# A change to a kernel

A Trainium2 kernel in Tile. Each change is traced through the code before it is run; then its result is given, and at the end why.

## The inputs

From the reference program:

~~~python
D_MODEL = 1024
BATCH = 1
SEQ = 256
DEPTH = 2
GRID_W = 64
CTX_LEN = 256
N_BRANCH = 4
BRANCH_W = 512
LRU_W = 512
LRU_BLOCKS = 8
LRU_BW = LRU_W // LRU_BLOCKS
LRU_CONV = 4
LRU_C = 8.0
GQA_HQ = 8
GQA_HKV = 2
GQA_DH = 64
WINDOW = 128
ATT_BLOCK = 128
MLA_H = 8
MLA_RQ = 384
MLA_RKV = 256
MLA_DN = 64
MLA_DR = 32
MLA_DV = 64
RET_H = 4
RET_DK = 128
RET_DV = 128
RET_CHUNK = 128
FF = 2816
ROPE_BASE = 10000.0
LN_EPS = 1e-5
MASK_VALUE = -1e30
DN_ALPHA = (2 * DEPTH) ** 0.25
DN_BETA = (8 * DEPTH) ** -0.25
IN_SIZES = (LRU_W, LRU_W, GQA_HQ * GQA_DH, GQA_HKV * GQA_DH, GQA_HKV * GQA_DH, MLA_RQ, MLA_RKV, MLA_DR, RET_H * RET_DK, RET_H * RET_DK, RET_H * RET_DV, RET_H * RET_DV, N_BRANCH * D_MODEL)
IN_COLS = sum(IN_SIZES)
kernel_name = 'hybrid_gated_parallel_diffusion_block'
~~~

The reference program's inputs, by name, type and shape:

~~~text
x: float32 [1, 256, 1024]
c: float32 [1, 1024]
ctx: float32 [1, 256, 1024]
c_ctx: float32 [1024]
w_mod: float32 [2, 1024, 9216]
b_mod: float32 [2, 9216]
ln_g: float32 [2, 3, 1024]
ln_b: float32 [2, 3, 1024]
ffn_w_in: float32 [2, 2, 1024, 5632]
ffn_w_out: float32 [2, 2, 2816, 1024]
w_in: float32 [2, 1024, 8608]
lru_conv_w: float32 [2, 4, 512]
lru_conv_b: float32 [2, 512]
lru_w_a: float32 [2, 2, 8, 64, 64]
lru_b_a: float32 [2, 2, 512]
lru_w_x: float32 [2, 2, 8, 64, 64]
lru_b_x: float32 [2, 2, 512]
lru_lambda: float32 [2, 2, 512]
gqa_sink: float32 [2, 8]
mla_q_norm: float32 [2, 384]
mla_kv_norm: float32 [2, 256]
mla_w_uq: float32 [2, 384, 768]
mla_w_ukv: float32 [2, 256, 1024]
ret_decay: float32 [2, 2, 4]
ret_gn_g: float32 [2, 512]
w_branch: float32 [2, 4, 512, 1024]
w_out: float32 [2, 1024, 1024]
~~~

## The kernel

This version passes the check below. Parts that the changes do not touch are left out, as marked.

~~~python
from contextlib import ExitStack
import numpy as np
import concourse.bass as bass
import concourse.tile as tile
from concourse import mybir
from concourse._compat import with_exitstack
# ... lines 7 to 12 stand in the diff
PSUM = bass.MemoryType.PSUM
D = 1024
KD = 8
L = 256
T = 512
DEPTH = 2
FF = 2816
KF = FF // 128
EPS = 1e-5
ALPHA = (2 * DEPTH) ** 0.25
LAT = slice(0, L)
CTX = slice(L, T)
OFF = {}
# ... lines 26 to 32 left out
for _n, _s in (("b_mod", 72), ("ln_g", 24), ("ln_b", 24), ("conv_w", 16), ("conv_b", 4), ("b_a", 8), ("b_x", 8),
# ... lines 34 to 44 left out
def host_constants():
    t = np.arange(L)
    rows, cols = (t // 64).astype(np.float32), (t % 64).astype(np.float32)
    def rope(dim):
# ... lines 49 to 53 left out
        for p in range(128):
            w = p % dim
            pos = rows if w < da else cols
            part = (w % da) // nf
# ... lines 58 to 65 left out
    put("ident", np.eye(128))
    perm = np.zeros((128, 128))
    perm[np.arange(128) ^ 32, np.arange(128)] = 1.0
    put("perm", perm)
    i = np.arange(128)
    m = np.zeros((128, 2, 128))
    m[:, 0, :] = np.where(128 + i[None, :] - i[:, None] <= 128, 0.0, -1e30)
    m[:, 1, :] = np.where(128 + i[:, None] - i[None, :] <= 128, 0.0, -1e30)
    put("maskb", m.reshape(128, 256))
# ... lines 75 to 77 left out
        put(name + "sin", sn)
    d = np.zeros((128, 4, 2, L), np.float32)
    j = np.arange(128)[:, None]
    q = np.arange(L)[None, :]
    for kt in range(2):
        key = kt * 128 + j
        d[:, 0, kt] = np.maximum(q - key, 0)
        d[:, 1, kt] = np.maximum(key - q, 0)
# ... lines 86 to 98 stand in the diff
    def dump(self, key, ap):
        if key in self.dbg:
            self.nc.gpsimd.dma_start(out=self.dbg[key], in_=ap)
    def pool(self, name, bufs, **kw):
        return self.ctx.enter_context(self.tc.tile_pool(name=name, bufs=bufs, **kw))
    def tmp(self, n=T):
        t = self.p_g.tile([128, T], F32, tag="tmp", bufs=5, name=self.name("tmp"))
        return t[:, :n] if n != T else t
    def lu(self):
        return self.p_g.tile([128, T], F32, tag="lu", bufs=2, name=self.name("lu"))
    def sa(self, n):
        t = self.p_tmp.tile([128, T], F32, tag="sa", bufs=3, name=self.name("sa"))
        return t[:, :n] if n != T else t
    def ht(self, s=0):
        return self.p_tmp.tile([128, L], F32, tag=f"h{s}", bufs=5, name=self.name("ht"))
    def acc(self):
        return self.ps.tile([128, T], F32, tag="acc", bufs=4, name=self.name("acc"))
    def ps_s(self):
        return self.ps.tile([128, T], F32, tag="s", bufs=2, name=self.name("pss"))
    def ps_t(self):
        return self.ps.tile([128, T], F32, tag="t", bufs=2, name=self.name("pst"))
    def load_w(self, src, view, splits=None):
# ... lines 121 to 123 left out
        raw = self.p_w.tile([128, 1024], F32, tag="raw", bufs=self.raw_bufs, name=self.name("raw"))
        nc.sync.dma_start(out=raw[:, :n].rearrange("p (a b) -> p a b", b=b), in_=src)
        hi = self.p_w.tile([128, 1024], F32R, tag="hi", bufs=self.hi_bufs, name=self.name("hi"))
        lo = self.p_w.tile([128, 1024], F32R, tag="lo", bufs=self.hi_bufs, name=self.name("lo"))
# ... lines 128 to 135 left out
    def load_cols(self, w, k0, nk, c0, nc_):
        src = w[k0 * 128:(k0 + nk) * 128, c0:c0 + nc_].rearrange("(k p) c -> p k c", p=128)
        hi, lo = self.load_w(src, (nk, nc_))
        return (hi[:, :nk * nc_].rearrange("p (k c) -> p k c", c=nc_),
                lo[:, :nk * nc_].rearrange("p (k c) -> p k c", c=nc_))
    def mm3(self, out, wh, wl, xh, xl, start, stop):
        mm = self.nc.tensor.matmul
        mm(out, wh, xh, start=start, stop=False)
        mm(out, wh, xl, start=False, stop=False)
        mm(out, wl, xh, start=False, stop=stop)
    def gemm_cols(self, w, kt, c0, ncols, xh, xl, tok, evac, first=False, last=False):
        nb = (ncols + 127) // 128
        both = tok.stop == T
        halves = [(0, LAT), (1, CTX)]
        b0 = 0
        while b0 < nb:
            wide = 1 if last and both and kt > 8 and nb - b0 <= 2 else 2
            cw = min(128 * wide, ncols - b0 * 128)
            ku = 4 if wide == 2 else 8
            blocks = [(i, min(128, cw - i * 128)) for i in range((cw + 127) // 128)]
            staged = both and ((first and b0 == 0) or (last and b0 + wide >= nb))
            accs = [self.acc() for _ in blocks]
            accs2 = [self.acc() for _ in blocks] if staged and last else accs
            units = []
            for k0 in range(0, kt, ku):
                nk = min(ku, kt - k0)
                hi, lo = self.load_cols(w, k0, nk, c0 + b0 * 128, cw)
                units += [(k0 + k, hi[:, k], lo[:, k]) for k in range(nk)]
                if not staged:
                    for (i, m), a in zip(blocks, accs):
                        for kk, h, lw in units[-nk:]:
                            sl = slice(i * 128, i * 128 + m)
                            self.mm3(a[:m, tok], h[:, sl], lw[:, sl], xh[kk][:, tok], xl[kk][:, tok],
                                     kk == 0, kk == kt - 1)
                self.pump()
            if staged:
                for s, sl_t in halves:
                    for (i, m), a in zip(blocks, accs2 if s else accs):
                        for kk, h, lw in units:
                            sl = slice(i * 128, i * 128 + m)
                            self.mm3(a[:m, sl_t], h[:, sl], lw[:, sl], xh[kk][:, sl_t], xl[kk][:, sl_t],
                                     kk == 0, kk == kt - 1)
                        if last:
                            evac(b0 + i, a, (s,))
                if not last:
                    for (i, m), a in zip(blocks, accs):
                        evac(b0 + i, a, (0, 1))
            else:
                for (i, m), a in zip(blocks, accs):
                    evac(b0 + i, a, (0, 1) if both else (0,))
            b0 += wide
# ... lines 187 to 195 left out
        for _ in range(3):
# ... lines 197 to 200 left out
    def setup(self):
        nc = self.nc
        self.raw_bufs, self.hi_bufs = 3, 4
        self.p_c = self.pool("consts", 1)
        self.p_x = self.pool("x", 1)
        self.p_w = self.pool("w", 3)
        self.p_tmp = self.pool("tmp", 5)
        self.ps = self.pool("ps", 2, space=PSUM)
        c = self.p_c.tile([128, 128], F32, name="ident")
        nc.gpsimd.dma_start(out=c, in_=self.ins["cc"][:, 0:128])
        self.ident = c
        self.pp = []
        for l in range(DEPTH):
            t = self.p_c.tile([128, NPP], F32, name=f"pp{l}")
            nc.gpsimd.dma_start(out=t, in_=self.ins["pp"][l])
            self.pp.append({k: t[:, o:o + s] for k, (o, s) in PP.items()})
        onesd = self.p_c.tile([128, 128], F32, name="onesd")
        nc.vector.memset(onesd, 1.0 / D)
        self.onesd = onesd
        self.Rall = self.p_x.tile([128, KD, T], F32, name="R")
        self.R = [self.Rall[:, d] for d in range(KD)]
        self.xh = [self.p_x.tile([128, T], F32R, name=f"xh{d}") for d in range(KD)]
# ... lines 223 to 233 stand in the diff
        ab, z, u, u2, p = sm("ab"), sm("z"), sm("u"), sm("u2"), sm("p")
        nc.vector.tensor_scalar(out=ab, in0=x, scalar1=-1.0, scalar2=None, op0=ALU.mult)
        nc.vector.tensor_tensor(out=ab, in0=ab, in1=x, op=ALU.min)
        nc.scalar.activation(out=z, in_=ab, func=AF.Exp)
        nc.vector.tensor_scalar(out=u, in0=z, scalar1=2.0, scalar2=None, op0=ALU.add)
        nc.vector.reciprocal(out=u, in_=u)
        nc.vector.tensor_tensor(out=u, in0=u, in1=z, op=ALU.mult)
        nc.vector.tensor_tensor(out=u2, in0=u, in1=u, op=ALU.mult)
        nc.vector.memset(p, 2.0 / 17)
        for k in (15, 13, 11, 9, 7, 5, 3, 1):
            nc.vector.tensor_tensor(out=p, in0=p, in1=u2, op=ALU.mult)
            nc.vector.tensor_scalar(out=p, in0=p, scalar1=2.0 / k, scalar2=None, op0=ALU.add)
        nc.vector.tensor_tensor(out=p, in0=p, in1=u, op=ALU.mult)
        nc.vector.tensor_scalar(out=out, in0=x, scalar1=-1.0, scalar2=0.0, op0=ALU.mult, op1=ALU.max)
        nc.vector.tensor_tensor(out=out, in0=out, in1=p, op=ALU.add)
    def small(self, n, nm):
        return self.p_c.tile([128, n], F32, name=self.name(nm))
    def derived(self):
        nc = self.nc
        self.dv = []
        for l in range(DEPTH):
            pp = self.pp[l]
            x = self.small(16, "spx")
            nc.vector.tensor_copy(out=x[:, 0:8], in_=pp["lam"])
            nc.vector.tensor_copy(out=x[:, 8:16], in_=pp["dec"])
            sp = self.small(16, "sp")
            self.softplus_neg(sp, x, 16)
            c2 = self.small(8, "c2")
            nc.vector.tensor_scalar(out=c2, in0=sp[:, 0:8], scalar1=-2.0, scalar2=None, op0=ALU.mult)
            c4 = self.small(8, "c4")
            nc.vector.tensor_scalar(out=c4, in0=sp[:, 0:8], scalar1=-4.0, scalar2=None, op0=ALU.mult)
            lg = self.small(8, "lg")
            nc.vector.tensor_scalar(out=lg, in0=sp[:, 8:16], scalar1=-1.0, scalar2=None, op0=ALU.mult)
            hba = self.small(16, "hb")
            nc.vector.tensor_scalar(out=hba[:, 0:8], in0=pp["b_a"], scalar1=0.5, scalar2=None, op0=ALU.mult)
            nc.vector.tensor_scalar(out=hba[:, 8:16], in0=pp["b_x"], scalar1=0.5, scalar2=None, op0=ALU.mult)
            gn = self.small(4, "gnh")
            nc.vector.tensor_scalar(out=gn, in0=pp["gn"], scalar1=0.5, scalar2=None, op0=ALU.mult)
# ... lines 272 to 307 stand in the diff
        if self.modq is not None:
            for _ in self.modq:
                pass
        self.modq = None
    def gate_scalar(self, l, k, f):
        g = self.p_c.tile([128, KD, 2], F32, name=self.name("g"))
        self.nc.vector.tensor_scalar(out=g, in0=self.mod[l][:, k], scalar1=f, scalar2=None, op0=ALU.mult)
        return g
    def affine(self, l, ks, kb, lnl=None, lni=None):
        nc = self.nc
        A = self.p_c.tile([128, KD, 2], F32, name=self.name("A"))
        nc.vector.tensor_scalar(out=A, in0=self.mod[l][:, ks], scalar1=1.0, scalar2=None, op0=ALU.add)
        if lnl is None:
            return A, self.mod[l][:, kb]
        B = self.p_c.tile([128, KD, 2], F32, name=self.name("B"))
        g = self.pp[lnl]["ln_g"][:, lni * 8:(lni + 1) * 8].rearrange("p (d i) -> p d i", i=1).to_broadcast([128, KD, 2])
        b = self.pp[lnl]["ln_b"][:, lni * 8:(lni + 1) * 8].rearrange("p (d i) -> p d i", i=1).to_broadcast([128, KD, 2])
        nc.vector.tensor_tensor(out=B, in0=A, in1=b, op=ALU.mult)
        nc.vector.tensor_tensor(out=B, in0=B, in1=self.mod[l][:, kb], op=ALU.add)
        nc.vector.tensor_tensor(out=A, in0=A, in1=g, op=ALU.mult)
        return A, B
    def modulate(self, d, n, AB, s):
        A, B = AB
        tok = slice(s * L, s * L + L)
        h = self.ht(s)
        self.nc.scalar.activation(out=h, in_=n[:, tok], func=AF.Identity, scale=A[:, d, s:s + 1], bias=B[:, d, s:s + 1])
        self.split(h, self.xh[d][:, tok], self.xl[d][:, tok])
    def residual(self, d, acc, G, streams):
        for s in streams:
            sl = slice(s * L, s * L + L)
            self.nc.vector.scalar_tensor_tensor(out=self.R[d][:, sl], in0=acc[:, sl], scalar=G[:, d, s:s + 1],
                                                in1=self.R[d][:, sl], op0=ALU.mult, op1=ALU.add)
    def ln_begin(self):
        self.ln = {}
# ... lines 342 to 349 stand in the diff
            if d == 0:
                nc.scalar.activation(out=st["sq"][:, tok], in_=r, func=AF.Square)
                nc.gpsimd.tensor_copy(out=st["sr"][:, tok], in_=r)
                continue
            sq = self.ht(s)
            nc.scalar.activation(out=sq, in_=r, func=AF.Square)
            if d < KD - 1:
                nc.gpsimd.tensor_tensor(out=st["sq"][:, tok], in0=st["sq"][:, tok], in1=sq, op=ALU.add)
                nc.gpsimd.tensor_tensor(out=st["sr"][:, tok], in0=st["sr"][:, tok], in1=r, op=ALU.add)
            else:
                ps = self.ps_s()
                st[s] = pm, pq = ps[:, 0:L], ps[:, L:T]
                nc.tensor.matmul(pm, self.onesd, st["sr"][:, tok], start=True, stop=False)
                nc.tensor.matmul(pm, self.onesd, r, start=False, stop=True)
                nc.tensor.matmul(pq, self.onesd, st["sq"][:, tok], start=True, stop=False)
                nc.tensor.matmul(pq, self.onesd, sq, start=False, stop=True)
    def ln_end(self, s, AB, gb, out=None):
        nc, st = self.nc, self.ln
        g, b = gb
        tok = slice(s * L, s * L + L)
        pm, pq = st[s]
        new = lambda: self.ht(s)
        v = new()
        nc.scalar.activation(out=v, in_=pm, func=AF.Square)
        nc.vector.scalar_tensor_tensor(out=v, in0=pq, scalar=EPS, in1=v, op0=ALU.add, op1=ALU.subtract)
        rs = self.rsqrt(v, new)
        for d in range(KD):
            r = self.R[d][:, tok]
# ... lines 378 to 380 left out
            if out is None:
                A, B = AB
                nc.gpsimd.tensor_scalar(out=r, in0=t, scalar1=g[:, d:d + 1], scalar2=b[:, d:d + 1],
                                        op0=ALU.mult, op1=ALU.add)
                h = new()
                nc.scalar.activation(out=h, in_=t, func=AF.Identity, scale=A[:, d, s:s + 1], bias=B[:, d, s:s + 1])
                self.split(h, self.xh[d][:, tok], self.xl[d][:, tok])
            else:
                nc.vector.tensor_scalar(out=r, in0=t, scalar1=g[:, d:d + 1], scalar2=b[:, d:d + 1],
                                        op0=ALU.mult, op1=ALU.add)
                nc.sync.dma_start(out=out[d * 128:(d + 1) * 128, :], in_=r)
    def ln_scalars(self, l, i, f):
        g = self.small(KD, "lng")
        b = self.small(KD, "lnb")
# ... lines 395 to 409 stand in the diff
                    s = self.sa(n)
# ... lines 411 to 421 stand in the diff
                self.residual(d, a, G, ss)
                self.ln_add(d, ss)
# ... lines 424 to 429 stand in the diff
        nc = self.nc
        self.l = l
        self.both = l < DEPTH - 1
        self.streams = (0, 1) if self.both else (0,)
        self.tq = slice(0, T if self.both else L)
        self.g_bufs = 20
        with self.tc.tile_pool(name=self.name("mix"), bufs=1) as self.p_g:
            c = self.p_g.tile([128, NCC - 128], F32, name=self.name("cc"))
            nc.gpsimd.dma_start(out=c, in_=self.ins["cc"][:, 128:])
            self.cst = {k: c[:, o - 128:o - 128 + s] for k, (o, s) in CC.items() if k != "ident"}
            self.ones = self.p_g.tile([128, 128], F32, name=self.name("ones"))
            self.nc.vector.memset(self.ones, 1.0)
            self.onesh = self.p_g.tile([128, 128], F32, name=self.name("onesh"))
            self.nc.vector.memset(self.onesh, 1.0 / 128)
            self.win = self.ins["w_in"][l]
            n = self.tq.stop
            xd = [self.p_d.tile([128, n], F32, name=self.name("xd")) for _ in range(KD)]
            for d in range(KD):
                self.nc.gpsimd.dma_start(out=xd[d], in_=self.R[d][:, self.tq])
            self.M = self.R
            self.merged = False
            self.gqa_in()
            self.lru_in()
            out_b = self.gqa()
# ... lines 454 to 459 stand in the diff
            out_d = self.ret()
            self.merge(2, out_c)
            self.merge(3, out_d)
            self.finish(xd, after)
# ... lines 464 to 469 stand in the diff
            self.split(self.M[d][:, tq], mh[d][:, tq], ml[d][:, tq])
            self.nc.gpsimd.dma_start(out=self.R[d][:, tq], in_=xd[d])
        G = self.gate_scalar(l, 5, 0.5)
        self.ln_begin()
        def ev(d, a, ss):
            self.residual(d, a, G, ss)
            self.ln_add(d, ss)
            if d == KD - 1:
                after(ss[0])
        self.gemm_cols(self.ins["w_out"][l], KD, 0, D, mh, ml, tq, ev, last=True)
    def proj(self, name, ncols, tok, evac, off=0, first=False):
        self.gemm_cols(self.win, KD, OFF[name] + off, ncols, self.xh, self.xl, tok, evac, first=first)
    def lru_in(self):
        self.lab = "lru_in"
        nc = self.nc
        pp = self.pp[self.l]
        self.xa = [None] * 4
        def ev(c, a, _s):
            x = self.g()
            self.xa[c] = x
            w = lambda j: pp["conv_w"][:, c * 4 + j:c * 4 + j + 1]
            nc.scalar.activation(out=x, in_=a, func=AF.Identity, scale=w(2), bias=pp["conv_b"][:, c:c + 1])
            a2 = a.rearrange("p (s t) -> p s t", s=2)
            x2 = x.rearrange("p (s t) -> p s t", s=2)
            for j, sh in ((0, -2), (1, -1), (3, 1)):
                o = slice(max(0, -sh), L - max(0, sh))
                i = slice(max(0, sh), L - max(0, -sh))
                nc.vector.scalar_tensor_tensor(out=x2[:, :, o], in0=a2[:, :, i], scalar=w(j), in1=x2[:, :, o],
                                               op0=ALU.mult, op1=ALU.add)
        self.proj("ax", 512, slice(0, T), ev)
    def lru(self):
# ... lines 501 to 523 stand in the diff
                nc.vector.tensor_scalar(out=rc, in0=e, scalar1=0.5, scalar2=0.5, op0=ALU.mult, op1=ALU.add)
                nc.vector.scalar_tensor_tensor(out=e, in0=t, scalar=-1.0, in1=rc, op0=ALU.add, op1=ALU.mult)
                nc.vector.scalar_tensor_tensor(out=rc, in0=e, scalar=2.0, in1=rc, op0=ALU.add, op1=ALU.mult)
                rcs.append(rc)
            nc.scalar.activation(out=t4, in_=t4, func=AF.Sqrt, scale=-1.0)
            for i in range(4):
                c, d = 2 * cp + i // 2, i % 2
                ix = d * 4 + c
# ... lines 532 to 538 stand in the diff
                nc.vector.tensor_tensor(out=u, in0=u, in1=s, op=ALU.mult)
                nc.vector.tensor_scalar(out=rc, in0=rc, scalar1=2.0, scalar2=-1.0, op0=ALU.mult, op1=ALU.add)
                rv = slice(None) if d == 0 else slice(None, None, -1)
                cx, lt = (lambda z: z[:, 1][:, rv]), (lambda z: z[:, 0][:, rv])
                end = L - 1 if d == 0 else 0
                nc.vector.tensor_tensor_scan(out=cx(s), data0=cx(rc), data1=cx(u), initial=0.0,
                                             op0=ALU.mult, op1=ALU.add)
                nc.vector.tensor_tensor_scan(out=lt(s), data0=lt(rc), data1=lt(u), initial=s[:, 1, end:end + 1],
                                             op0=ALU.mult, op1=ALU.add)
                if d == 1:
                    m = len(self.streams)
                    nc.gpsimd.tensor_tensor(out=half(x)[:, 0:m], in0=t4[:, 2 * i - 2:2 * i - 2 + m], in1=s[:, 0:m],
                                            op=ALU.add)
    def lru_out(self):
# ... lines 553 to 555 left out
        def ev(c, a, _s):
            y = self.tmp(tq.stop)
            nc.scalar.activation(out=y, in_=a[:, tq], func=AF.Gelu_apprx_tanh)
            nc.gpsimd.tensor_tensor(out=self.xa[c][:, tq], in0=self.xa[c][:, tq], in1=y, op=ALU.mult)
        self.proj("ay", 512, tq, ev)
    def rope_shuffle(self, x, kind, nf, rows=slice(0, 128)):
        nc = self.nc
        t, u = self.ht(0), self.ht(1)
        xl = x[:, LAT]
# ... lines 565 to 568 left out
    def rope_perm(self, x):
# ... lines 570 to 572 left out
        xl = x[:, LAT]
# ... lines 574 to 577 left out
    def attend(self, scores, nk, scale, PT, j, nq, sink=None, mask=None):
# ... lines 579 to 584 left out
        st = self.p_tmp.tile([128, 8], F32, tag="st", bufs=8, name=self.name("st"))
# ... lines 586 to 601 left out
        pt = self.ps_t()
# ... lines 603 to 613 left out
    def heads(self, qk, V, scale, out, sinks=None, window=False):
        nc = self.nc
        for s in self.streams:
            kts = [0, 1, 2, 3] if s == 0 else [2, 3]
            PTs = []
            for h in range(2):
                q, k = qk(h)
                PT = self.p_g.tile([128, 4, 256], F32, tag="PT", bufs=2, name=self.name("PT"))
# ... lines 622 to 633 left out
    def gqa_in(self):
# ... lines 635 to 656 left out
        pt = self.ps_t()
# ... lines 658 to 662 left out
    def gqa(self):
        self.lab = "gqa"
        outs = []
        pp, dv = self.pp[self.l], self.dv[self.l]
# ... lines 667 to 681 left out
    def rms_norm(self, raw, gam, tok):
# ... lines 683 to 685 left out
        for i, x in enumerate(raw):
            sq = self.tmp(n)
# ... lines 688 to 690 left out
        hi, lo = [], []
# ... lines 692 to 699 left out
    def mla_in(self):
# ... lines 701 to 704 left out
        def ev(lst, tok):
            def f(i, a, _s):
                t = self.g()
                nc.scalar.copy(out=t[:, tok], in_=a[:, tok])
                lst.append(t)
            return f
        self.proj("ckv", 256, full, ev(ckv, full))
        src = self.win[:, OFF["ckr"]:OFF["ckr"] + 32].rearrange("(k p) c -> p k c", p=128)
# ... lines 713 to 715 left out
        hi, lo = self.load_w(src, (8, 32), sp)
# ... lines 717 to 724 left out
        pp = self.pp[self.l]
        self.ckv = self.rms_norm(ckv, pp["kvn"], full)
        self.cq = self.rms_norm(cq, pp["qn"], tq)
    def mla(self):
# ... lines 729 to 733 left out
        for grp in range(2):
# ... lines 735 to 742 left out
            hi, lo = self.load_w(wkv, (2, 512), sp)
            ch, cl = self.ckv
            kh = []
            for pr in range(2):
                a = self.acc()
                for k in range(2):
                    sl = slice(k * 512 + pr * 128, k * 512 + pr * 128 + 128)
                    self.mm3(a, hi[:, sl], lo[:, sl], ch[k], cl[k], k == 0, k == 1)
                ev, od = self.g(), self.g()
# ... lines 752 to 759 left out
            for t in range(4):
                a = self.acc()[:, 0:256]
                ts_ = slice(t * 128, t * 128 + 128)
                for k in range(2):
                    sl = slice(k * 512 + 256, k * 512 + 512)
# ... lines 765 to 770 left out
            for k0, nk in ((0, 2), (2, 1)):
# ... lines 772 to 780 left out
                hi, lo = self.load_w(wq, (nk, 384), sp)
                for b in range(3):
                    for k in range(nk):
                        sl = slice(k * 384 + b * 128, k * 384 + b * 128 + 128)
                        kk = k0 + k
# ... lines 786 to 790 left out
            for pr in range(2):
                a = qa[pr]
                ev, od = self.g(), self.g()
# ... lines 794 to 816 left out
    def ret_heads(self, hp, dd):
# ... lines 818 to 822 left out
        def ev(lst, tok):
            def f(i, a, _s):
                t = self.g()
                nc.scalar.copy(out=t[:, tok], in_=a[:, tok])
                self.rope_perm(t)
                lst[i] = t
            return f
# ... lines 830 to 832 left out
        accs = [self.acc()[:, 0:256] for _ in range(4)]
        for k0 in (0, 4):
            hi, lo = self.load_cols(self.win, k0, 4, OFF["dv"] + hp * 256, 256)
            for t in range(4):
                ts_ = slice(t * 128, t * 128 + 128)
                for k in range(4):
                    kk = k0 + k
# ... lines 840 to 852 left out
        for i in range(2):
# ... lines 854 to 867 left out
                S = self.p_g.tile([128, 4, 256], F32, tag="PT", bufs=2, name=self.name("SW"))
# ... lines 869 to 882 left out
            sq = self.tmp(n)
# ... lines 884 to 898 left out
    def merge(self, k, br):
# ... lines 900 to 903 left out
        bh = [self.p_g.tile([128, T], F32R, tag="br", bufs=8, name=self.name("bh")) for _ in range(4)]
        bl = [self.p_g.tile([128, T], F32R, tag="br", bufs=8, name=self.name("bl")) for _ in range(4)]
        for i in range(4):
            self.split(br[i][:, tq], bh[i][:, tq], bl[i][:, tq])
        first = not self.merged
        self.merged = True
        tg = {}
        for dp in range(4):
# ... lines 912 to 915 left out
            def ev_p(i, a, _s):
                d = 2 * dp + i
                if first:
                    nc.vector.scalar_tensor_tensor(out=self.M[d][:, tq], in0=tg[i], scalar=1.0, in1=a[:, tq],
                                                   op0=ALU.add, op1=ALU.mult)
                else:
                    nc.vector.scalar_tensor_tensor(out=tg[i], in0=tg[i], scalar=1.0, in1=a[:, tq],
                                                   op0=ALU.add, op1=ALU.mult)
                    nc.gpsimd.tensor_tensor(out=self.M[d][:, tq], in0=self.M[d][:, tq], in1=tg[i], op=ALU.add)
            self.proj("gt", 256, tq, ev_g, off=k * D + dp * 256)
            self.gemm_cols(self.ins["w_branch"][self.l, k], 4, dp * 256, 256, bh, bl, tq, ev_p)
# ... lines 927 to 960 stand in the diff
@with_exitstack
def block(ctx: ExitStack, tc: tile.TileContext, ins, out, dbg=None):
    Kernel(ctx, tc, ins, out, dbg).run()
def layout(inputs):
    a = {k: np.asarray(v) for k, v in inputs.items()}
    f = np.ascontiguousarray
    cc, dd = host_constants()
    col = lambda v: v.reshape(-1, 128).T
    pp = []
    for l in range(DEPTH):
        parts = [col(a["b_mod"][l]), col(a["ln_g"][l]), col(a["ln_b"][l]),
                 a["lru_conv_w"][l].reshape(4, 4, 128).transpose(2, 1, 0).reshape(128, 16), col(a["lru_conv_b"][l]),
                 col(a["lru_b_a"][l]), col(a["lru_b_x"][l]), col(a["lru_lambda"][l]), col(a["mla_q_norm"][l]),
                 col(a["mla_kv_norm"][l]), col(a["ret_gn_g"][l]),
                 np.broadcast_to(a["gqa_sink"][l], (128, 8)),
                 np.broadcast_to(a["ret_decay"][l].reshape(8), (128, 8))]
        pp.append(np.concatenate(parts, axis=1))
    gates = np.zeros((DEPTH, 128, 4, 2, 2, 128), np.float32)
    for i, nm in enumerate(("lru_w_a", "lru_w_x")):
        w = a[nm].reshape(DEPTH, 2, 4, 2, 64, 64)
        for h in range(2):
# ... lines 982 to 990 stand in the diff
    from concourse.bass_utils import run_bass_kernel_spmd
    nc = bacc.Bacc("TRN2", target_bir_lowering=False, num_devices=1)
    arrays, aps = {}, {}
    for name, arr in layout(inputs).items():
        arrays[f"in_{name}"] = arr
        aps[name] = nc.dram_tensor(f"in_{name}", arr.shape, mybir.dt.from_np(arr.dtype), kind="ExternalInput").ap()
    out = nc.dram_tensor("out_0", (D, L), F32, kind="ExternalOutput").ap()
# ... lines 998 to 1000 left out
    return np.ascontiguousarray(r.results[0]["out_0"].T)[None]
~~~

## The check

Each version is built for the chip and then run in the instruction-level simulator with its race detector on. The run must end, and the outputs must be finite and agree with the reference within bounds. A version can fail by a data race, a semaphore race, a deadlock, NaN or inf, wrong values, a read of memory that it has not written, or a refusal by the build. The simulator fills memory that was never written with NaN and refuses most reads of bytes that still belong to an earlier tile. Tile gives a tile its slot at its first write; tiles of one tag take their slots in the order in which the code first writes them, while other ready work may be reordered; a deadlock over slots is found when the kernel is built.

## Change 1, to the kernel above

~~~diff
--- before.py
+++ after.py
@@ -7,6 +7,7 @@
 F32 = mybir.dt.float32
 F32R = mybir.dt.float32r
 I32 = mybir.dt.int32
+BF16 = mybir.dt.bfloat16
 AF = mybir.ActivationFunctionType
 ALU = mybir.AluOpType
 AX = mybir.AxisListType
@@ -86,13 +87,20 @@
         d[:, 2, kt] = L + q - key
         d[:, 3, kt] = L - q + key
     return c, d.reshape(128, 4, T)
+CHUNKS = {
+    (0, 0): [(0, 2, 2), (0, 4, 2), (0, 3, 2)],
+    (0, "mix"): [(0, 5, 2), (0, 7, 2), (0, 6, 2)],
+    (0, 1): [(0, 8, 2), (1, 1, 2), (1, 0, 2), (1, 2, 2)],
+    (1, 0): [(1, 4, 2), (1, 3, 2), (1, 5, 1), (1, 7, 1), (1, 6, 1), (1, 8, 1)],
+    (1, 1): [],
+}
 class Kernel:
     def __init__(self, ctx, tc, ins, out, dbg=None):
         self.ctx, self.tc, self.nc, self.ins, self.out = ctx, tc, tc.nc, ins, out
         self.dbg = dbg or {}
         self.uid = 0
         self.lab = ""
-        self.modq, self.every, self.tick = None, 1, 0
+        self.modq, self.rate, self.due = None, 0.0, 0.0
     def name(self, s):
         self.uid += 1
         return f"{self.lab}.{s}_{self.uid}"
@@ -223,11 +231,15 @@
         self.xl = [self.p_x.tile([128, T], F32R, name=f"xl{d}") for d in range(KD)]
         self.p_d = self.pool("spill", 1, space=bass.MemoryType.DRAM)
         self.mod = [self.p_c.tile([128, 9, KD, 2], F32, name=f"mod{l}") for l in range(DEPTH)]
-        ct = self.p_c.tile([128, KD, 2], F32, name="ct")
-        nc.gpsimd.dma_start(out=ct, in_=self.ins["cT"])
-        self.s32 = self.p_c.tile([128, KD, 32], F32, name="s32")
-        nc.vector.memset(self.s32, 0.0)
-        nc.scalar.activation(out=self.s32[:, :, 0:2], in_=ct, func=AF.Silu)
+        self.sel = self.p_c.tile([128, 2], F32, name="sel")
+        nc.vector.tensor_reduce(out=self.sel, in_=self.ident.rearrange("p (c i) -> p i c", i=32)[:, 0:2], axis=AX.X,
+                                op=ALU.add)
+    def broadcast_source(self, row):
+        nc = self.nc
+        nc.gpsimd.dma_start(out=row, in_=self.ins["cR"])
+        nc.scalar.activation(out=row, in_=row, func=AF.Silu)
+        self.sd = self.p_d.tile([16, 128], F32, name="sd")
+        nc.gpsimd.dma_start(out=self.sd, in_=row)
     def softplus_neg(self, out, x, n):
         nc = self.nc
         sm = lambda nm: self.p_c.tile([128, n], F32, name=self.name(nm))
@@ -272,36 +284,61 @@
             ns = self.small(8, "nsink")
             nc.vector.tensor_scalar(out=ns, in0=pp["sink"], scalar1=-1.0, scalar2=None, op0=ALU.mult)
             self.dv.append({"c2": c2, "c4": c4, "lg": lg, "hba": hba[:, 0:8], "hbx": hba[:, 8:16], "gn": gn, "nsink": ns})
-    def mod_steps(self, l, k):
+    def first_mod(self, j, pool, tags):
         nc = self.nc
         acc = self.ps_t()
-        for kk in range(KD):
-            raw = self.p_w.tile([128, 1024], F32, tag="raw", bufs=self.raw_bufs, name=self.name("mraw"))
-            nc.sync.dma_start(out=raw, in_=self.ins["w_mod"][l, kk * 128:(kk + 1) * 128, k * D:(k + 1) * D])
+        for u in range(2):
+            raw = pool.tile([128, 1024], F32, tag=tags[(2 * j + u) % len(tags)], bufs=1, name=self.name("wp"))
+            nc.sync.dma_start(out=raw, in_=self.ins["w_mod0"][j, u])
             for c in range(4):
-                nc.tensor.matmul(acc[32 * c:32 * c + 32, 0:256], self.s32[:, kk, :], raw[:, 256 * c:256 * c + 256],
-                                 start=kk == 0, stop=kk == KD - 1, tile_position=(0, 32 * c))
-            if kk < KD - 1:
-                yield
+                nc.tensor.matmul(acc[32 * c:32 * c + 32, 0:256], self.s32[:, 4 * u + c, :], raw[:, 256 * c:256 * c + 256],
+                                 start=u == 0, stop=u == 1, tile_position=(0, 32 * c))
+        nc.gpsimd.dma_start(out=self.R[j], in_=self.ins["xT"][j * 128:(j + 1) * 128, :])
         row = self.ht()
         nc.vector.tensor_copy(out=row, in_=acc[:, 0:256])
         pt = self.ps_t()
-        for j in range(2):
-            nc.tensor.transpose(pt[:, j * 128:(j + 1) * 128], row[:, j * 128:(j + 1) * 128], self.ident)
-        for j in range(2):
-            src = pt[:, j * 128:(j + 1) * 128].rearrange("p (c i) -> p c i", i=32)[:, :, 0:2]
-            b = self.pp[l]["b_mod"][:, k * 8:(k + 1) * 8].rearrange("p (c j) -> p c j", j=2)[:, :, j:j + 1]
-            dst = self.mod[l][:, k].rearrange("p (c j) i -> p c j i", j=2)[:, :, j, :]
-            nc.vector.tensor_tensor(out=dst, in0=src, in1=b.to_broadcast([128, 4, 2]), op=ALU.add)
-        yield
-    def mod_queue(self, chunks, every):
-        def steps():
-            for c in chunks:
-                yield from self.mod_steps(*c)
-        self.modq, self.every, self.tick = steps(), every, 0
+        for i in range(2):
+            nc.tensor.matmul(pt[:, 2 * i:2 * i + 2], row[:, i * 128:(i + 1) * 128], self.sel, start=True, stop=True)
+        A, B = self.AB0
+        b = lambda k: self.pp[0]["b_mod"][:, k * 8 + j:k * 8 + j + 1].to_broadcast([128, 2])
+        nc.vector.scalar_tensor_tensor(out=A[:, j], in0=pt[:, 0:2], scalar=1.0, in1=b(1), op0=ALU.add, op1=ALU.add)
+        nc.vector.tensor_tensor(out=B[:, j], in0=pt[:, 2:4], in1=b(0), op=ALU.add)
+        for s in range(2):
+            self.modulate(j, self.R[j], self.AB0, s)
+        nc.gpsimd.tensor_scalar(out=self.R[j], in0=self.R[j], scalar1=ALPHA, scalar2=None, op0=ALU.mult)
+    def mod_steps(self, chunks):
+        nc = self.nc
+        part = self.p_c.tile([128, 9, KD, 2], F32, tag="part", bufs=1, name=self.name("part"))
+        for half in range(2):
+            sb = self.p_tmp.tile([128, 1024], F32, tag="ss", bufs=1, name=self.name("sb"))
+            sb = sb.rearrange("p (i k) -> p i k", i=2)
+            src = self.sd.rearrange("(i a) b -> i (a b)", i=2)[:, half * T:half * T + T]
+            nc.sync.dma_start(out=sb, in_=src.partition_broadcast(128))
+            for n, (l, k, ns) in enumerate(chunks):
+                for d in range(0, KD, 2):
+                    raw = self.p_w.tile([128, 1024], F32, tag="raw", bufs=self.raw_bufs, name=self.name("mraw"))
+                    raw = raw.rearrange("p (d k) -> p d k", d=2)
+                    r0 = k * D + d * 128
+                    nc.sync.dma_start(out=raw, in_=self.ins["w_modT"][l, r0:r0 + 256, half * T:half * T + T].rearrange(
+                        "(d p) k -> p d k", p=128))
+                    for e in range(2):
+                        for i in range(ns):
+                            junk = self.ht(i).bitcast(BF16)
+                            dst = (part if half else self.mod[l])[:, k, d + e, i:i + 1]
+                            nc.vector.scalar_tensor_tensor(out=junk, in0=raw[:, e], scalar=1.0, in1=sb[:, i],
+                                                           op0=ALU.mult, op1=ALU.mult, accum_out=dst)
+                    if half and d == KD - 2:
+                        m = self.mod[l][:, k, :, 0:ns]
+                        b = self.pp[l]["b_mod"][:, k * 8:(k + 1) * 8].rearrange("p (d i) -> p d i", i=1)
+                        nc.vector.tensor_tensor(out=m, in0=m, in1=part[:, k, :, 0:ns], op=ALU.add)
+                        nc.vector.tensor_tensor(out=m, in0=m, in1=b.to_broadcast([128, KD, ns]), op=ALU.add)
+                    yield
+    def mod_queue(self, chunks, units):
+        self.modq, self.rate, self.due = self.mod_steps(chunks), 8 * len(chunks) / units, 0.0
     def pump(self):
-        self.tick += 1
-        if self.modq is not None and self.tick % self.every == 0:
+        self.due += self.rate
+        while self.modq is not None and self.due >= 1.0:
+            self.due -= 1.0
             if next(self.modq, 1) == 1:
                 self.modq = None
     def mod_drain(self):
@@ -342,8 +379,8 @@
     def ln_add(self, d, streams):
         nc, st = self.nc, self.ln
         if d == 0:
-            st["sq"] = self.p_tmp.tile([128, T], F32, tag="ssq", bufs=1, name=self.name("ssq"))
-            st["sr"] = self.p_tmp.tile([128, T], F32, tag="ssr", bufs=1, name=self.name("ssr"))
+            ss = self.p_tmp.tile([128, 1024], F32, tag="ss", bufs=1, name=self.name("ss"))
+            st["sq"], st["sr"] = ss[:, 0:T], ss[:, T:2 * T]
         for s in streams:
             tok = slice(s * L, s * L + L)
             r = self.R[d][:, tok]
@@ -395,15 +432,19 @@
         self.nc.vector.tensor_scalar(out=g, in0=self.pp[l]["ln_g"][:, i * 8:(i + 1) * 8], scalar1=f, scalar2=None, op0=ALU.mult)
         self.nc.vector.tensor_scalar(out=b, in0=self.pp[l]["ln_b"][:, i * 8:(i + 1) * 8], scalar1=f, scalar2=None, op0=ALU.mult)
         return g, b
-    def ffn(self, l, f, gate, streams, after):
+    def ffn(self, l, f, gate, streams, after, chunks):
         self.lab = f"ffn{l}{f}"
         nc = self.nc
         tok = slice(0, T if len(streams) == 2 else L)
         n = tok.stop
         w1, w2 = self.ins["ffn_w_in"][l, f], self.ins["ffn_w_out"][l, f]
         with self.tc.tile_pool(name=self.name("ffn"), bufs=1) as ph:
-            hh = [ph.tile([128, T], F32R, name=self.name("hh")) for _ in range(KF)]
-            hl = [ph.tile([128, T], F32R, name=self.name("hl")) for _ in range(KF)]
+            pre = {}
+            if (l, f) == (0, 0):
+                pre = self.prologue(ph, w1)
+            if chunks:
+                self.mod_queue(chunks, 4 * (KF // 2) - len(pre) * 2)
+            hh, hl = [], []
             for jp in range(KF // 2):
                 sa = {}
                 def ev_a(i, a, _s):
@@ -411,11 +452,21 @@
                     nc.scalar.activation(out=s, in_=a[:, tok], func=AF.Silu)
                     sa[i] = s
                 def ev_b(i, a, _s):
+                    if i == 0:
+                        for lst, nm in ((hh, "hh"), (hl, "hl")):
+                            t = ph.tile([128, 2, T], F32R, tag=f"{nm}{jp}", bufs=1, name=self.name(nm))
+                            lst.extend([t[:, 0], t[:, 1]])
                     j = jp * 2 + i
                     nc.vector.tensor_tensor(out=sa[i], in0=sa[i], in1=a[:, tok], op=ALU.mult)
                     self.split(sa[i], hh[j][:, tok], hl[j][:, tok])
-                self.gemm_cols(w1, KD, jp * 256, 256, self.xh, self.xl, tok, ev_a, first=jp == 0)
-                self.gemm_cols(w1, KD, FF + jp * 256, 256, self.xh, self.xl, tok, ev_b, first=jp == 0)
+                for c0, ev in ((0, ev_a), (FF, ev_b)):
+                    c0 += jp * 256
+                    if c0 in pre:
+                        for i, a in enumerate(pre[c0]):
+                            ev(i, a, (0, 1))
+                    else:
+                        self.gemm_cols(w1, KD, c0, 256, self.xh, self.xl, tok, ev, first=jp == 0)
+            self.mod_drain()
             G = gate()
             self.ln_begin()
             def ev_y(d, a, ss):
@@ -424,6 +475,30 @@
                 if d == KD - 1:
                     after(ss[0])
             self.gemm_cols(w2, KF, 0, D, hh, hl, tok, ev_y, last=True)
+    def prologue(self, ph, w1):
+        nc = self.nc
+        scr = ph.tile([128, 2, T], F32, tag="hh4", bufs=1, name=self.name("scr"))
+        ct = scr[:, 0, 128:144].rearrange("p (k i) -> p k i", i=2)
+        nc.gpsimd.dma_start(out=ct, in_=self.ins["cT"])
+        self.s32 = scr[:, 1, 0:256].rearrange("p (k i) -> p k i", i=32)
+        nc.vector.memset(self.s32, 0.0)
+        nc.scalar.activation(out=self.s32[:, :, 0:2], in_=ct, func=AF.Silu)
+        tags = [f"{nm}{jp}" for jp in range(5, KF // 2) for nm in ("hh", "hl")]
+        cols = [0, FF, 256]
+        accs = {c: [self.acc(), self.acc()] if c != 256 else [self.ps_s(), self.ps_s()] for c in cols}
+        units = {}
+        for j in range(KD):
+            self.first_mod(j, ph, tags)
+            if j % 4 == 0:
+                units = {c: self.load_cols(w1, j, 4, c, 256) for c in cols}
+            for c in cols:
+                hi, lo = units[c]
+                for i in range(2):
+                    sl = slice(i * 128, i * 128 + 128)
+                    self.mm3(accs[c][i], hi[:, j % 4, sl], lo[:, j % 4, sl], self.xh[j], self.xl[j], j == 0, j == KD - 1)
+        self.broadcast_source(scr[0:16, 0, 0:128])
+        self.derived()
+        return accs
     def g(self, dt=F32):
         return self.p_g.tile([128, T], dt, tag="g", bufs=self.g_bufs, name=self.name("g"))
     def mixer(self, l, after):
@@ -454,6 +529,8 @@
             self.mla_in()
             self.lru()
             self.lru_out()
+            if l == 0:
+                self.mod_queue(CHUNKS[0, "mix"], 96)
             self.merge(1, out_b)
             out_c = self.mla()
             self.merge(0, self.xa)
@@ -464,6 +541,7 @@
     def finish(self, xd, after):
         self.lab = "finish"
         l, tq = self.l, self.tq
+        self.mod_drain()
         mh = [self.g(F32R) for _ in range(KD)]
         ml = [self.g(F32R) for _ in range(KD)]
         for d in range(KD):
@@ -501,23 +579,24 @@
         self.lab = "lru"
         nc = self.nc
         dv = self.dv[self.l]
+        gws = []
+        for cp in range(2):
+            w = self.p_g.tile([128, 4, L], F32, tag="PT", bufs=2, name=self.name("gw"))
+            w = w.rearrange("p a c -> p (a c)").rearrange("p (k d i c) -> p k d i c", k=2, d=2, i=2)
+            nc.gpsimd.dma_start(out=w, in_=self.ins["lru_g"][self.l, :, 2 * cp:2 * cp + 2])
+            gws += [w[:, 0], w[:, 1]]
         for cp in range(2):
             t4 = self.Rall[:, 4:8].rearrange("p a (b c) -> p (a b) c", c=L) if self.both else self.Rall[:, :, CTX]
             half = lambda z: z.rearrange("p (s t) -> p s t", s=2)
             rcs = []
-            gws = []
             for i in range(4):
                 c, d = 2 * cp + i // 2, i % 2
-                if d == 0:
-                    gw = self.g()
-                    nc.gpsimd.dma_start(out=gw, in_=self.ins["lru_g"][self.l, :, c].rearrange("p d i c -> p (d i c)"))
-                    gws.append(gw.rearrange("p (d i c) -> p d i c", d=2, i=2))
                 ix = d * 4 + c
                 sc = lambda k: dv[k][:, ix:ix + 1]
                 t, rc = t4[:, 2 * i:2 * i + 2], half(self.g())
                 e = half(self.lu())
                 pa = self.ps_t()
-                nc.tensor.matmul(pa, gws[-1][:, d, 0], self.xa[c], start=True, stop=True)
+                nc.tensor.matmul(pa, gws[c][:, d, 0], self.xa[c], start=True, stop=True)
                 nc.scalar.activation(out=t, in_=half(pa), func=AF.Tanh, scale=0.5, bias=sc("hba"))
                 nc.scalar.activation(out=e, in_=t, func=AF.Exp, scale=sc("c4"), bias=sc("c4"))
                 nc.scalar.activation(out=t, in_=t, func=AF.Tanh, scale=sc("c2"), bias=sc("c2"))
@@ -532,7 +611,7 @@
                 x, s, rc = self.xa[c], t4[:, 2 * i:2 * i + 2], rcs[i]
                 u = half(self.lu())
                 px = self.ps_t()
-                nc.tensor.matmul(px, gws[i // 2][:, d, 1], x, start=True, stop=True)
+                nc.tensor.matmul(px, gws[c][:, d, 1], x, start=True, stop=True)
                 nc.scalar.activation(out=u, in_=half(px), func=AF.Tanh, scale=0.5, bias=dv["hbx"][:, ix:ix + 1])
                 nc.vector.scalar_tensor_tensor(out=u, in0=u, scalar=1.0, in1=half(x), op0=ALU.add, op1=ALU.mult)
                 nc.vector.tensor_tensor(out=u, in0=u, in1=rc, op=ALU.mult)
@@ -927,34 +1006,23 @@
     def run(self):
         nc = self.nc
         self.setup()
-        x = self.R
-        for d in range(KD):
-            nc.gpsimd.dma_start(out=x[d], in_=self.ins["xT"][d * 128:(d + 1) * 128, :])
-        self.mod_queue([(0, 1), (0, 0)], 1)
-        self.mod_drain()
-        AB = self.affine(0, 1, 0)
-        for d in range(KD):
-            for st in range(2):
-                self.modulate(d, x[d], AB, st)
-            nc.gpsimd.tensor_scalar(out=x[d], in0=x[d], scalar1=ALPHA, scalar2=None, op0=ALU.mult)
-        self.derived()
+        self.AB0 = tuple(self.p_c.tile([128, KD, 2], F32, name=f"AB0{i}") for i in range(2))
         for l in range(DEPTH):
             last = l == DEPTH - 1
             both = (0, 1)
             st = (0,) if last else both
-            self.mod_queue([(l, 2), (l, 4), (l, 3), (l, 5), (l, 7), (l, 6)], 1)
             self.ffn(l, 0, lambda: self.gate_scalar(l, 2, 0.5), both,
-                     self.ln_step(lambda: self.affine(l, 4, 3, l, 0), lambda: self.ln_scalars(l, 0, ALPHA)))
+                     self.ln_step(lambda: self.affine(l, 4, 3, l, 0), lambda: self.ln_scalars(l, 0, ALPHA)),
+                     CHUNKS[l, 0])
             self.mixer(l, self.ln_step(lambda: self.affine(l, 7, 6, l, 1), lambda: self.ln_scalars(l, 1, ALPHA)))
-            self.mod_queue([(l, 8)] + ([] if last else [(l + 1, 1), (l + 1, 0)]), 1)
             self.ffn(l, 1, lambda: self.gate_scalar(l, 8, 0.5), st,
                      self.ln_step(None if last else lambda: self.affine(l + 1, 1, 0, l, 2),
-                                  lambda: self.ln_scalars(l, 2, 1.0 if last else ALPHA), self.out if last else None))
+                                  lambda: self.ln_scalars(l, 2, 1.0 if last else ALPHA), self.out if last else None),
+                     CHUNKS[l, 1])
     def ln_step(self, affine, scalars, out=None):
         made = []
         def after(s):
             if not made:
-                self.mod_drain()
                 made.extend([affine() if affine else None, scalars()])
             self.ln_end(s, *made, out=out)
         return after
@@ -982,9 +1050,13 @@
             gates[:, h * 64:h * 64 + 64, :, :, i, h * 64:h * 64 + 64] = w[:, :, :, h].transpose(0, 3, 2, 1, 4)
     return {
         "xT": f(np.concatenate([a["x"][0].T, a["ctx"][0].T], axis=1)),
+        "cR": f(np.stack([a["c"][0], a["c_ctx"]]).reshape(16, 128)),
+        "w_mod0": f(np.stack([a["w_mod"][0, :, D:2 * D], a["w_mod"][0, :, :D]]).reshape(2, 2, 4, 128, KD, 128)
+                    .transpose(4, 1, 3, 2, 0, 5).reshape(KD, 2, 128, 1024)),
+        "w_modT": f(a["w_mod"].transpose(0, 2, 1)),
         "cT": f(np.stack([col(a["c"][0]), col(a["c_ctx"])], axis=-1)),
         "cc": cc, "dd": dd, "pp": f(np.stack(pp)), "lru_g": gates,
-        **{k: f(a[k]) for k in ("w_mod", "ffn_w_in", "ffn_w_out", "w_in", "mla_w_uq", "mla_w_ukv", "w_branch", "w_out")},
+        **{k: f(a[k]) for k in ("ffn_w_in", "ffn_w_out", "w_in", "mla_w_uq", "mla_w_ukv", "w_branch", "w_out")},
     }
 def kernel(**inputs):
     import concourse.bacc as bacc
~~~

### Trace

1. Hunks in order.
- `BF16` added.
- `CHUNKS`: (layer, k, ns) lists per phase; `rate`, `due` replace `every`, `tick`.
- `setup`: `ct`, `s32` leave; `sel` [128,2] reduced from `ident`; `broadcast_source` writes DRAM tile `sd` [16,128].
- `first_mod`: `ps_t` twice (tag "t", 2 slots), `wp` tiles in pool `ph` on tags hh5..hl10, writes `R[j]`, `AB0`, `xh[j]`, `xl[j]`.
- `mod_steps`: tags "part" (1), "ss" (1), "raw" (3), h0/h1; writes `mod[l]` by `accum_out`.
- `pump` runs steps by rate.
- `ln_add`: ssq/ssr merge into one "ss" tile [128,1024].
- `ffn`: hh/hl become [128,2,T] tiles with tags hh{jp}/hl{jp}; `pre`; drain before `gate()`.
- `prologue`: `scr` on tag hh4, four "acc", two "s" tiles, three `load_cols` per 4 trips.
- `mixer`, `finish`: queue and drain.
- `lru`: gate weights on tag "PT" (2 slots).
- `run`, `ln_step`, `layout`: drain removed, new inputs.

2. PSUM in `prologue`. Tags hold acc 4 + s 2 + t 2 = 8 banks. `accs` takes four acc and both s tiles for j = 0..7. `first_mod` uses `acc` and `pt` of tag "t"; trip j+1's `acc` needs the slot of trip j's `acc`, freed by `tensor_copy(out=row...)`, which depends on nothing later. Each held accumulator has its own bank, `start` at j == 0, `stop` at j == 7. No bank is over-subscribed.

3. Written-bits in `first_mod`. Matmul c writes partitions 32c..32c+31 with `start=u == 0`. The Trainium skill, "PSUM — Partial Sum Buffer", states that a first matmul clears bits only in the quadrants it writes, so four groups in four quadrants are independent. The two `pt` matmuls both have `start=True, stop=True`; the second clears bits of columns 0:2 but not data, and nothing accumulates afterwards. `pt[:, 0:2]` and `pt[:, 2:4]` are both written before the reads.

4. Values in `first_mod`. `w_mod0[j,u]` has axes (p, c, which, col) after `transpose(4, 1, 3, 2, 0, 5)`; its row is (4u+c)·128+p, matching `s32[:, 4 * u + c, :]`. Columns 0:128 are k=1 (`D:2 * D`), 128:256 are k=0. Partition 32c+i holds a partial sum over kk = c, 4+c. `sel[p,i]` = sum over c of `ident[p, 32c+i]`, so `row.T @ sel` adds the four partials. `A = (pt + 1) + b(1)`, `B = pt + b(0)` equals the old `affine(0, 1, 0)`. `s32` columns 2..31 are zero by the memset. The arithmetic agrees.

5. Weight slots. Three `load_cols` at j=0 take three of four hi/lo slots. At j=4 the first new load takes the fourth; the others wait for `mm3` of j=3, which depends on `first_mod(3)` and on nothing later. No cycle. `tags` has 12 names, index (2j+u) % 12 runs 0..11 then 0..3; j=6,u=0 reuses hh5 after j=0's matmuls. Each is 4 KiB, the size of [128,2,T] 4-byte elements. `scr` frees hh4 after the `sd` DMA, long before jp=4.

6. `scr` regions. `ct` is [0,128:144], `s32` is [1,0:256], `row` is [0:16, 0, 0:128]; disjoint, each written before it is read. Row r of `cR` is i·8+a, so `(i a) b -> i (a b)` with i=2 gives 1024 values per stream.

7. `pre` in `ffn(0,0)`. Keys 0, FF, 256: jp=0 uses 0 and 2816, jp=1 uses 256 from `pre` and runs 3072 by `gemm_cols`. That needs two acc slots, freed by jp=0's evacuations. `sa` has 3 slots: jp=1's second `sa` waits on jp=0's `ev_b`, written earlier. Closed by code order.

8. Pump count. 22 gemm calls less 3 = 19, two pumps each = 38 = 44 − 6. Steps: 2 halves × 4 × len(chunks) = 8·len, matching `rate`. Rounding leftovers go to `mod_drain`. With the queue empty `due` grows harmlessly, and `mod_queue` resets it.

9. Coverage of `mod`. ffn(0,0): k=2,4,3, drained before `gate()` and `affine(0, 4, 3)`. Mixer 0: k=5,7,6, drained at the head of `finish`. ffn(0,1): (0,8),(1,1),(1,0),(1,2). ffn(1,0): (1,4),(1,3) with ns=2, and k=5,7,6,8 with ns=1. `ffn(1,1)` has no chunks and drains nothing. Every k is produced before use; the ns=1 entries need a closer look.

10. Who writes `mod[1][:, 5, :, 1]`? `dst = (part if half else self.mod[l])[:, k, d + e, i:i + 1]` with `for i in range(ns)` writes only i=0 for ns=1. `m = self.mod[l][:, k, :, 0:ns]` also touches only column 0. The removed code wrote both columns through `dst = self.mod[l][:, k].rearrange(...)`. No other printed line writes `mod`, and `setup` has no memset for it. Column 1 of k=5,6,7,8 in layer 1 stays unwritten.

11. Who reads it? `finish` of layer 1 calls `self.gate_scalar(l, 5, 0.5)`, whose line is `tensor_scalar(out=g, in0=self.mod[l][:, k], ...)`, the full [128, KD, 2] slice. That reads 8 unwritten elements per partition, on every schedule. `affine(1, 7, 6, 1, 1)` reads `mod[1][:, 7]` and `[:, 6]` whole, and `gate_scalar(1, 8, 0.5)` does the same.

12. How does the read show? `mod1` lives in `p_c`, opened first in `setup` and kept to the end, with its own name, so no earlier tile owned those bytes; the refusal for bytes of an earlier tile does not apply by the printed lines. The bytes hold the NaN fill, so `g[:, :, 1]` becomes NaN. Consumers take `G[:, d, s:s + 1]` and `A[:, d, s:s + 1]`; in layer 1's `finish` and `ffn(1,1)` the tokens stop at L, `both` in `gemm_cols` is false, and `evac` gets `(0,)`. The NaN reaches `g`, `A`, `B` only, not `out`. It is still a read of unwritten memory yielding NaN in an intermediate.

13. Tag "ss" shared. `sb` and `ss` share one slot. `sb` is last read inside steps drained before `ln_add(0)`. The next `sb` waits for `ss`, whose last readers are the `onesd` matmuls at d=7 of both streams, written earlier. The `sb` DMA sits on the sync queue behind all `w2` loads those need. Half 1's `sb` waits on half 0's Vector reads, whose raw loads were issued before. No cycle.

14. "part": index k is unique inside each list, (0,1) having 8,1,0,2. Half 1 writes `part[:, k, :, 0:ns]` fully before the add at d = 6.

15. `junk`: `ht` is [128,256] fp32, as bf16 [128,512], equal to `raw[:, e]` and `sb[:, i]`. All operands start at partition 0 in SBUF, `dst` is fp32. The Trainium skill does not say whether a bf16 main output alters the accumulated sum, nor whether the builder objects to it. Open, and a build-time matter if it does.

16. `lru` on "PT": two tiles, 4 KiB each, `gws[c]` for c = 0..3 matches `2 * cp:2 * cp + 2`. They follow `gqa`'s PT tiles and are freed before `mla`. The `heads` lines are left out. SBUF grows only by `part` (576 B), `AB0` and `sel`, while `s32` (1 KiB) leaves `p_c`.

17. Weighing. No race or slot cycle appears. The certain defect is step 11: the whole-slice read of `mod[1][:, 5]` with column 1 never written, first met in layer 1's `finish`. By step 12 the bytes carry the NaN fill and belong to no earlier tile, so the expected report is NaN on the way in `g`, with a report of an unwritten read second. A pass remains possible because the NaN never reaches `out`. The bf16 `junk` with `accum_out` is only a possible refusal. Forecast: NaN at that read.

Verdict before the run: it produces NaN or inf (chance of passing: 27 in 100).

### Result

The version read memory that it had not written, or went out of bounds.

~~~text
RuntimeError: Attempt to read data for sbuf tensor mod1_98 (id: 28) accessed memory that's partially uninitialized
~~~

## Trying a fix

Steps 10 and 11 found it: `mod1_98` is the tile `mod1` from `setup`. In layer 1, k=5 to 8 with `ns=1` get column 0 alone, and `gate_scalar` and `affine` still read `0:2`: 8 of 16 values per partition, hence "partially uninitialized". Their reads must stop at `ns`.

~~~diff
--- before.py
+++ after.py
@@ -349,18 +349,23 @@
     def gate_scalar(self, l, k, f):
         g = self.p_c.tile([128, KD, 2], F32, name=self.name("g"))
-        self.nc.vector.tensor_scalar(out=g, in0=self.mod[l][:, k], scalar1=f, scalar2=None, op0=ALU.mult)
+        ns = 1 if l == DEPTH - 1 and k >= 5 else 2
+        self.nc.vector.tensor_scalar(out=g[:, :, 0:ns], in0=self.mod[l][:, k, :, 0:ns], scalar1=f, scalar2=None,
+                                     op0=ALU.mult)
         return g
     def affine(self, l, ks, kb, lnl=None, lni=None):
         nc = self.nc
         A = self.p_c.tile([128, KD, 2], F32, name=self.name("A"))
-        nc.vector.tensor_scalar(out=A, in0=self.mod[l][:, ks], scalar1=1.0, scalar2=None, op0=ALU.add)
+        ns = 1 if l == DEPTH - 1 and min(ks, kb) >= 5 else 2
+        a = A[:, :, 0:ns]
+        nc.vector.tensor_scalar(out=a, in0=self.mod[l][:, ks, :, 0:ns], scalar1=1.0, scalar2=None, op0=ALU.add)
         if lnl is None:
             return A, self.mod[l][:, kb]
         B = self.p_c.tile([128, KD, 2], F32, name=self.name("B"))
-        g = self.pp[lnl]["ln_g"][:, lni * 8:(lni + 1) * 8].rearrange("p (d i) -> p d i", i=1).to_broadcast([128, KD, 2])
-        b = self.pp[lnl]["ln_b"][:, lni * 8:(lni + 1) * 8].rearrange("p (d i) -> p d i", i=1).to_broadcast([128, KD, 2])
-        nc.vector.tensor_tensor(out=B, in0=A, in1=b, op=ALU.mult)
-        nc.vector.tensor_tensor(out=B, in0=B, in1=self.mod[l][:, kb], op=ALU.add)
-        nc.vector.tensor_tensor(out=A, in0=A, in1=g, op=ALU.mult)
+        g = self.pp[lnl]["ln_g"][:, lni * 8:(lni + 1) * 8].rearrange("p (d i) -> p d i", i=1).to_broadcast([128, KD, ns])
+        b = self.pp[lnl]["ln_b"][:, lni * 8:(lni + 1) * 8].rearrange("p (d i) -> p d i", i=1).to_broadcast([128, KD, ns])
+        o = B[:, :, 0:ns]
+        nc.vector.tensor_tensor(out=o, in0=a, in1=b, op=ALU.mult)
+        nc.vector.tensor_tensor(out=o, in0=o, in1=self.mod[l][:, kb, :, 0:ns], op=ALU.add)
+        nc.vector.tensor_tensor(out=a, in0=a, in1=g, op=ALU.mult)
         return A, B
     def modulate(self, d, n, AB, s):
~~~

The reads of `mod1` for k=5, 7, 6 and 8 now touch column 0 alone, which the accumulations write. Column 1 of `g`, `A` and `B` stays unwritten there, but `residual`, `modulate` and `ln_end` take only s=0. No tile, slot or byte is added. What remains is a value error or race in the run's tail that the stop hid, such as from the bf16 `junk`; a pass is likely. Chance of passing: 86 in 100.

The patched version passed the check.

The run confirms that the whole-slice reads were the fault; the patched version was not run on a chip. The patch cures it and gives up nothing. "must stop at `ns`" is too strong: writing column 1 would also serve. `modulate` does not take "only s=0": in the printed lines it is now called only in `first_mod`, for both streams of `AB0`. The test `>= 5` repeats the `ns` of `CHUNKS[1, 0]` by hand; both need changing together.

## Why change 1 failed

The deciding rule comes from the message: a Vector read, such as this `tensor_scalar`, that covers partly unwritten bytes of a tile is refused, whether or not the values are used later. Before the change the removed `dst` wrote both columns for every k, which protected the whole-slice reads. By the printed code only the checker objects: the operations are elementwise and layer 1's consumers here take stream 0 (chip not run).

The trace in hindsight. The trace reached the real cause but forecast the wrong failure: NaN instead of a refused read. Steps 10 and 11 found it. Step 12 went wrong: "so `g[:, :, 1]` becomes NaN" is false, because the simulator refused the read and stopped there. The step's "yielding NaN in an intermediate" falls with it. Step 12 weighed only the refusal for bytes of an earlier tile, though the check also names a read of memory that was never written. Step 17 inherited it: "expected report is NaN on the way in `g`". Its "A pass remains possible because the NaN never reaches `out`" is false too: step 11 has the read on every schedule, and the read is refused wherever its values go. Step 16 rests in part on the `heads` lines, which are left out. The open doubt of step 15 is settled for the check: the patched version keeps the bf16 `junk` with `accum_out` and passes.

To carry over. When a change makes a producer fill only part of a tile, compare every reader's slice with the written slice. A wider Vector read of never-written elements is refused by the simulator even when those values never reach the output.
